# A change to a kernel

A Trainium2 kernel in Tile. Each change is traced through the code before it is run; then its result is given, and at the end why.

## The inputs

From the reference program:

~~~python
D_MODEL = 1024
BATCH = 1
SEQ = 256
DEPTH = 2
D_FF = 2816
FFN_RESIDUAL = 0.5
SSD_HEADS = 16
SSD_HEAD_DIM = 64
D_SSM = SSD_HEADS * SSD_HEAD_DIM
SSD_GROUPS = 2
D_STATE = 128
CONV_WIDTH = 4
CHUNK = 128
CONV_CH = D_SSM + 2 * SSD_GROUPS * D_STATE
POOL_WINDOWS = (2, 4, 8, 16)
POOL_GROUP = 256
D_POOL = POOL_GROUP * len(POOL_WINDOWS)
IN_PROJ = D_SSM + CONV_CH + SSD_HEADS + D_POOL
D_MIX_EVEN = D_SSM + D_POOL
ATTN_HEADS = 16
ATTN_KV_HEADS = 4
ATTN_GROUP = ATTN_HEADS // ATTN_KV_HEADS
ATTN_HEAD_DIM = 64
WINDOW = 128
BLOCK = 128
QKV_DIM = (ATTN_HEADS + 2 * ATTN_KV_HEADS) * ATTN_HEAD_DIM
MEM_LEN = 256
MEM_HEADS = 4
MEM_HEAD_DIM = D_MODEL // MEM_HEADS
EPS = 1e-6
N_EVEN = (DEPTH + 1) // 2
N_ODD = DEPTH // 2
kernel_name = "hybrid_ssd_pool_swa_macaron_trunk"
~~~

The reference program's inputs, by name, type and shape:

~~~text
x: float32 [1, 256, 1024]
mem: float32 [1, 256, 1024]
mem_norm: float32 [1024]
mem_wkv: float32 [1024, 2048]
mem_knorm: float32 [256]
ffn1_norm: float32 [2, 1024]
ffn1_wi: float32 [2, 1024, 5632]
ffn1_wo: float32 [2, 2816, 1024]
mix_norm: float32 [2, 1024]
ssd_in_proj: float32 [1, 1024, 3600]
ssd_conv_w: float32 [1, 4, 1536]
ssd_conv_b: float32 [1, 1536]
ssd_dt_bias: float32 [1, 16]
ssd_a_log: float32 [1, 16]
ssd_d: float32 [1, 16]
ssd_norm: float32 [1, 1024]
pool_w: float32 [1, 4, 256, 256]
pool_scale: float32 [1, 1024]
even_out_proj: float32 [1, 2048, 1024]
attn_wqkv: float32 [1, 1024, 1536]
attn_bqkv: float32 [1, 1536]
attn_qnorm: float32 [1, 64]
attn_knorm: float32 [1, 64]
attn_sinks: float32 [1, 16]
attn_wo: float32 [1, 1024, 1024]
attn_bo: float32 [1, 1024]
xattn_norm: float32 [2, 1024]
xattn_wq: float32 [2, 1024, 1024]
xattn_qnorm: float32 [2, 256]
xattn_wo: float32 [2, 1024, 1024]
ffn2_norm: float32 [2, 1024]
ffn2_wi: float32 [2, 1024, 5632]
ffn2_wo: float32 [2, 2816, 1024]
~~~

## The kernel

This version passes the check below. Parts that the changes do not touch are left out, as marked.

~~~python
import math
from contextlib import ExitStack
import concourse.bass as bass
import concourse.tile as tile
from concourse import mybir
from concourse._compat import with_exitstack
F32 = mybir.dt.float32
F32R = mybir.dt.float32r
I32 = mybir.dt.int32
AF = mybir.ActivationFunctionType
ALU = mybir.AluOpType
AX = mybir.AxisListType
PSUM = bass.MemoryType.PSUM
P = 128
D = 1024
NT = 256
KT = 8
DFF = 2816
NFF = 22
EPS = 1e-6
# ... lines 21 to 37 stand in the diff
def constant_columns(np):
    c = np.zeros((P, C_END), np.float32)
    i = np.arange(P)
    c[:, C_TRI:C_TRI + P] = i[:, None] <= i[None, :]
# ... lines 42 to 49 left out
class Trunk:
# ... lines 51 to 54 left out
        self.rawp = pool("raw", 3)
        self.wp = pool("wsplit", 5)
        self.xp = pool("resid", 1)
        self.sp = pool("small", 2)
        self.mm = pool("mm", 4, space=PSUM)
        self.aux = pool("aux", 4, space=PSUM)
    def bank(self, name="mmb"):
        return self.mm.tile([P, 512], F32, tag="mm", name=name)
    def abank(self, name="auxb"):
        return self.aux.tile([P, 512], F32, tag="aux", name=name)
    def load(self, src, a, b):
        raw = self.rawp.tile([P, a, b], F32, tag="raw", name="raw")
        self.nc.sync.dma_start(out=raw, in_=src)
        return raw
    def split(self, raw, a, b):
        nc = self.nc
        hi = self.wp.tile([P, a, b], F32R, tag="whi", name="whi")
        lo = self.wp.tile([P, a, b], F32R, tag="wlo", name="wlo")
        nc.scalar.copy(hi, raw)
# ... lines 74 to 80 stand in the diff
    def load_chunk(self, by_part=False):
# ... lines 82 to 93 stand in the diff
        def get(k, c, n=P):
            hi, lo = units[k // step]
            return hi[:, k % step, c:c + n], lo[:, k % step, c:c + n]
        self.ready.append(get)
        parts = [lambda u=u: part(u) for u in range(0, ka, step)]
        return (loads, parts) if by_part else parts
    def take(self):
        while self.started < min(self.taken + 2, len(self.chunks)):
            self.start_chunk()
        self.taken += 1
        return self.ready[self.taken - 1]
    def defer(self, key, fn, i=None, plus=0):
        lag = LAGS[key] if i is None else LAGS[key][i]
        self.tasks.append((self.now + lag + plus, fn))
    def tick(self, n=1):
# ... lines 109 to 118 stand in the diff
        due = sorted((t for t in self.tasks if which(t[0])), key=lambda t: t[0])
        self.tasks = [t for t in self.tasks if not which(t[0])]
        for _, fn in due:
            fn()
        self.in_task = False
    def flush(self):
        while self.tasks:
            first = min(t[0] for t in self.tasks)
            self.run_tasks(lambda due: due == first)
    def mm3(self, ps, w, x, start, stop, then=None):
        mm = self.nc.tensor.matmul
        (wh, wl), (xh, xl) = w, x
        mm(ps, lhsT=wh, rhs=xh, start=start, stop=False, skip_group_check=True)
        mm(ps, lhsT=wh, rhs=xl, start=False, stop=False, skip_group_check=True)
        mm(ps, lhsT=wl, rhs=xh, start=False, stop=stop, skip_group_check=True)
# ... lines 134 to 139 stand in the diff
        order = ([(g, k) for k in range(KT) for g in groups] if late
                 else [(g, k) for g in groups for k in range(KT)])
        for (ps, get, c, first), k in order:
            self.mm3(ps, get(k, c), self.hk(k), first and k == 0, k == 7,
                     then if k == 7 and ps is groups[-1][0] else None)
    def rsqrt(self, v, n, y=None, scale=1.0):
# ... lines 146 to 164 left out
    def rstd(self, acc, n, pool, tag, name='', then=None, wide=True):
        nc = self.nc
        r = self.sp.tile([P, 2], F32, tag="rcol", name="rcol")
        rb = pool.tile([P, NT], F32, tag=tag, name="rb", bufs=2) if wide else None
        dg = self.sp.tile([P, 2, P], F32, tag="diag", name="diag", bufs=1) if wide else None
# ... lines 170 to 176 left out
            v = self.sp.tile([P, 2], F32, tag="var", name="var")
# ... lines 178 to 187 left out
        def spread():
            bc = self.abank("rbc")
            for b in range(2):
                nc.tensor.matmul(bc[:, b * P:(b + 1) * P], lhsT=self.ones, rhs=dg[:, b, :],
                                 start=True, stop=True)
            nc.scalar.copy(rb, bc[:, :NT])
            if then:
                then()
# ... lines 196 to 201 left out
    def square_into(self, acc, src, first):
        nc = self.nc
        if first:
            nc.scalar.activation(acc, src, AF.Square)
            return
# ... lines 207 to 275 stand in the diff
            dma = (nc.gpsimd if gi else nc.scalar).dma_start
            at = 0
            for name, n in group:
                self.ofs[name] = (gi, at)
                if name == "bq":
                    dma(out=rows[at:at + n, :], in_=a["attn_bqkv"][0, :D].rearrange("(r c) -> r c", c=P))
# ... lines 282 to 284 left out
                else:
# ... lines 286 to 288 left out
                    src = (v.rearrange("l (r c) -> (l r) c", c=P) if len(v.shape) == 2
                           else v.rearrange("(r c) -> r c", c=P))
                    dma(out=rows[at:at + n, :], in_=src)
                at += n
            cols = cp.tile([P, at], F32, name=f"cols{gi}")
            self.cols.append(cols)
            if gi:
# ... lines 296 to 302 stand in the diff
        self.dist = cst[:, C_DIST:C_DIST + 2 * P]
        self.cnt = cst[:, C_CNT:C_CNT + 64].rearrange("p (k t) -> p k t", t=16)
        self.blk = cst[:, C_BLK:C_BLK + 2]
    def turn(self, cols, rows, n):
        ps = self.abank("colT")
        self.nc.tensor.transpose(ps[:, :n], rows[:n, :], self.idn[:n, :n])
        self.nc.vector.tensor_copy(cols, ps[:, :n])
# ... lines 310 to 446 stand in the diff
        dtb = sml("dtb", [P, 2, 16])
        expa = sml("expa", [P, 2, 16])
        for c in range(2):
            nc.scalar.dma_start(out=dtb[:, c, :], in_=a["ssd_dt_bias"].to_broadcast([P, 16]))
            nc.scalar.dma_start(out=expa[:, c, :], in_=a["ssd_a_log"].to_broadcast([P, 16]))
# ... lines 452 to 455 left out
        st = self.ssd = {}
        bc = sml("bc", [P, 4, NT])
# ... lines 458 to 492 left out
            c = ep.tile([P, NT], F32, tag="cc", name="cc", bufs=3)
# ... lines 494 to 519 left out
        w, ps = self.take(), self.abank("dt")[:, :NT]
        self.project([(ps, w, 0, True)], then=lambda: nc.scalar.copy(d16, ps[:16]))
# ... lines 522 to 526 left out
    def mixer(self, gain, es_steps, after):
        nc, a = self.nc, self.a
        with ExitStack() as es:
            ap = es.enter_context(self.tc.tile_pool(name="mix", bufs=1, reuse_waits="tile"))
            zp = es.enter_context(self.tc.tile_pool(name="mixz", bufs=2, reuse_waits="tile"))
            hs = es.enter_context(ExitStack())
            hp = hs.enter_context(self.tc.tile_pool(name="heads", bufs=1, reuse_waits="tile"))
            y = ap.tile([P, 8, NT], F32, name="y")
            xsn = hp.tile([P, 2, D], F32, name="xsn")
            p_hi8, p_lo8 = (ap.tile([P, 8, NT], F32R, name=n) for n in ("p_hi8", "p_lo8"))
# ... lines 537 to 545 left out
            def turn(j):
                ps = self.abank("xsN")
                for t in range(2):
                    for c in range(2):
                        nc.tensor.transpose(ps[:, c * 256 + t * P:c * 256 + (t + 1) * P],
                                            y[:, 2 * j + t, c * P:(c + 1) * P], self.idn)
                nc.scalar.copy(xsn[:, :, 256 * j:256 * j + 256], ps.rearrange("p (c n) -> p c n", c=2))
# ... lines 553 to 583 left out
            tp = ts.enter_context(self.tc.tile_pool(name="mixt", bufs=2, reuse_waits="tile"))
# ... lines 585 to 621 left out
            for f in range(8):
                if f == 6:
# ... lines 624 to 626 left out
                    kp = es.enter_context(self.tc.tile_pool(name="yn", bufs=1, reuse_waits="tile"))
                    y_hi, y_lo = (kp.tile([P, 8, NT], F32R, name=n) for n in ("y_hi", "y_lo"))
# ... lines 629 to 633 left out
                nc.scalar.activation(z, ps, AF.Silu)
                nc.vector.tensor_tensor(out=y[:, f, :], in0=y[:, f, :], in1=z, op=ALU.mult)
                if f % 4 == 0:
                    gacc = zp.tile([P, NT], F32, tag="gacc", name="gacc")
                self.square_into(gacc, y[:, f, :], f % 4 == 0)
                if f % 4 == 3:
# ... lines 640 to 657 stand in the diff
            self.plan(w_in[:, c:c + 256], KT, 256, 4)
        self.plan(pool_w.rearrange("g k c -> (g k) c"), 8, 256, 4)
        for c in [2576 + 256 * j for j in range(4)] + [256 * j for j in range(4)]:
# ... lines 661 to 684 stand in the diff
        for c in range(2):
            nc.tensor.transpose(ps[:, 16 * c:16 * c + 16], d16[:, c * P:(c + 1) * P], self.idn[:16, :16])
        v, e, s, s2, dt = (sml(n, [P, 2, 16]) for n in ("v", "e", "s", "s2", "dt"))
        V = nc.vector
        V.tensor_tensor(out=v, in0=ps[:, :32].rearrange("p (c h) -> p c h", c=2), in1=dtb, op=ALU.add)
# ... lines 690 to 704 left out
    def decays(self, adt, sml):
        nc, V = self.nc, self.nc.vector
        ps = self.abank("acs")
# ... lines 708 to 718 left out
        V.tensor_tensor(out=at_lo, in0=pt[:16, :NT], in1=at_hi.bitcast(F32), op=ALU.subtract)
        return acs, off, at_hi, at_lo
    def put(self, hi, lo, ps, g):
        nc = self.nc
        nc.scalar.activation(hi, ps, AF.Identity, scale=g)
# ... lines 724 to 730 stand in the diff
        sq = mp.tile([P, D], F32, name="msq")
        ss = mp.tile([P, 2], F32, name="mss")
        for b in range(2):
            nc.scalar.activation(sq, raw[:, b, :], AF.Square, accum_out=ss[:, b:b + 1])
        nc.vector.tensor_scalar(out=ss, in0=ss, scalar1=1.0 / D, scalar2=EPS, op0=ALU.mult, op1=ALU.add)
# ... lines 736 to 739 left out
        def turn(m):
            ps = self.abank("memT")
            for b in range(2):
                nc.tensor.transpose(ps[:, b * P:(b + 1) * P], raw[:, b, m * P:(m + 1) * P], self.idn)
            self.put(self.t_hi[:, m, :], self.t_lo[:, m, :], ps[:, :NT], self.col("mem_norm", m))
# ... lines 745 to 759 left out
        for src, hi, lo in ((self.mk, self.mk_hi, self.mk_lo), (self.mv, self.mv_hi, self.mv_lo)):
# ... lines 761 to 765 left out
    def memory(self, kp, steps):
# ... lines 767 to 770 left out
        with ExitStack() as es:
            tp = es.enter_context(self.tc.tile_pool(name="memt", bufs=2, reuse_waits="tile"))
# ... lines 773 to 788 left out
                ks = tp.tile([P, 4], F32, tag="ks", name="ks")
                junk = tp.tile([P, 256], F32, tag="junk", name="junk")
                kn = tp.tile([P, 2, 512], F32, tag="kn", name="kn")
# ... lines 792 to 803 left out
                def turn(c, kn):
                    for q in range(4):
                        ps = self.abank("kT")
                        for b in range(2):
                            nc.tensor.transpose(ps[:, b * P:(b + 1) * P], kn[:, b, q * P:(q + 1) * P], self.idn)
                        f = 4 * c + q
                        nc.scalar.activation(self.mk[:, f, :], ps[:, :NT], AF.Identity,
                                             scale=self.col("mem_knorm", f % 2))
                self.defer('kT', lambda c=c, kn=kn: turn(c, kn))
    def token_mm(self, ps, w, ks, k0, t_hi, t_lo, b):
        tok = slice(b * P, (b + 1) * P)
        for k in range(*ks):
            f = k0 + k
            wh, wl = w(k, 0, 512)
# ... lines 818 to 821 left out
    def xattn(self, layer, gain):
        nc, a = self.nc, self.a
        with ExitStack() as es:
            ap = es.enter_context(self.tc.tile_pool(name="xat", bufs=1, reuse_waits="tile"))
            tp = es.enter_context(self.tc.tile_pool(name="xatt", bufs=2, reuse_waits="tile"))
            k_hi, k_lo = (ap.tile([P, KT, NT], F32R, name=n) for n in ("o_hi", "o_lo"))
# ... lines 828 to 830 left out
            st = {}
            def factors():
                nc.vector.scalar_tensor_tensor(out=r2, in0=self.R, scalar=1.0 / 256, in1=self.R,
# ... lines 834 to 841 stand in the diff
                nc.vector.tensor_tensor(out=sq[:, 0, :], in0=sq[:, 0, :], in1=sq[:, 1, :], op=ALU.add)
                for e in range(2):
                    self.put(q_hi[:, e, :], q_lo[:, e, :], bank[:, e * NT:(e + 1) * NT],
                             self.col("xattn_qnorm", 2 * layer + e))
                st["q", hd] = q_hi, q_lo, sq
            def qnorm(hd):
# ... lines 848 to 858 left out
            def scores(hd):
                q_hi, q_lo, _ = st.pop(("q", hd))
# ... lines 861 to 895 left out
            def output(hd):
                p_hi, p_lo = st.pop(("pt", hd))
                o = self.abank("oT")
                for e in range(2):
                    cc = slice(hd * 256 + e * P, hd * 256 + (e + 1) * P)
# ... lines 901 to 904 left out
                oh, ol = k_hi[:, 2 * hd:2 * hd + 2, :], k_lo[:, 2 * hd:2 * hd + 2, :]
                nc.scalar.copy(oh, o3)
                nc.vector.tensor_tensor(out=ol, in0=o3, in1=oh.bitcast(F32), op=ALU.subtract)
            for hd in range(4):
# ... lines 909 to 934 stand in the diff
            ap = es.enter_context(self.tc.tile_pool(name="att", bufs=1, reuse_waits="tile"))
            tp = es.enter_context(self.tc.tile_pool(name="attt", bufs=2, reuse_waits="tile"))
            k_hi, k_lo = (ap.tile([P, KT, NT], F32R, name=n) for n in ("ao_hi", "ao_lo"))
# ... lines 938 to 940 left out
                nc.gpsimd.tensor_scalar(out=ab[:, h, :], in0=self.dist, scalar1=-SLOPES[h], scalar2=None,
                                        op0=ALU.mult)
            kes = es.enter_context(ExitStack())
# ... lines 944 to 949 stand in the diff
            nc.vector.tensor_tensor(out=gg, in0=self.col("attn_qnorm"), in1=self.col("attn_knorm"), op=ALU.mult)
            vn = ap.tile([P, 2, NT], F32, name="vn")
            kn = kp.tile([P, 2, NT], F32, name="kn")
            kd = kp.tile([P, 2, 4, 2, 64], F32, name="kd")
            kt = ap.tile([P, 4, NT], F32, name="kt")
            st = {}
            def turn_keys():
# ... lines 957 to 965 left out
                st["sp"] = es.enter_context(self.tc.tile_pool(name="atts", bufs=3, reuse_waits="tile"))
            def keys_values():
                ss = ap.tile([P, 8], F32, name="ss")
# ... lines 969 to 987 left out
            def query(f, bank):
                g, i = f // 2, f % 2
                if i == 0:
                    st["qt", g] = tp.tile([P, 2, NT], F32, tag="qt", name="qt", bufs=3)
                qt = st["qt", g][:, i, :]
                nc.vector.tensor_tensor(out=qt, in0=bank, in1=self.RB, op=ALU.mult)
                sq = tp.tile([P, NT], F32, tag="asq", name="asq", bufs=3)
                nc.scalar.activation(sq, qt, AF.Square, bias=self.col("bq", f))
                nc.scalar.activation(qt, qt, AF.Identity, bias=self.col("bq", f))
                st["sq", f] = sq
# ... lines 998 to 1056 left out
            def turn(g, n):
                s = st["s", g][0]
                pt = self.abank("pT")
                for q in range(3):
                    nc.tensor.transpose(pt[:, q * P:(q + 1) * P], s[:, n, q * P:(q + 1) * P], self.idn)
                p = tp.tile([P, 384], F32, tag="pT", name="pT", bufs=3)
                nc.scalar.copy(p, pt[:, :384])
                st["p", g, n] = p
            def output(g, n):
# ... lines 1066 to 1073 left out
                if hf == 1:
                    f = 2 * g + n // 2
                    nc.scalar.copy(k_hi[:, f, :], o[:, :NT])
                    nc.vector.tensor_tensor(out=k_lo[:, f, :], in0=o[:, :NT], in1=k_hi[:, f, :].bitcast(F32),
                                            op=ALU.subtract)
            blocks = ((0, 0, P), (1, P, 384))
            wk = [self.take(), self.take()]
            banks = [self.bank(), self.bank()]
# ... lines 1082 to 1088 stand in the diff
                for key, fn in (("a_exps", exps), ("a_weights", weights)):
                    self.defer(key, lambda fn=fn, g=g: fn(g), g)
                for n in range(4):
                    self.defer("a_scores", lambda g=g, n=n: scores(g, n), 4 * g + n)
                    self.defer("a_turn", lambda g=g, n=n: turn(g, n), 4 * g + n)
                    self.defer("a_out", lambda g=g, n=n: output(g, n), 4 * g + n)
            for f in range(8):
                if f % 2 == 0:
                    w = self.take()
# ... lines 1098 to 1104 stand in the diff
        for g in range(4):
            self.plan(wqkv[:, g * 256:(g + 1) * 256], KT, 256, 4)
        for f0 in range(0, KT, 2):
            self.plan(wo[f0 * P:(f0 + 2) * P, :], 2, D, 1)
    def run(self):
        a = self.a
        self.chunks, self.ready, self.started, self.taken = [], [], 0, 0
        self.tasks, self.now, self.count, self.in_task, self.waiting = [], 0, 0, False, None
        self.other_side = "right" if self.tc.default_side == "left" else "left"
        self.plan_ffn(a["ffn1_wi"][0], a["ffn1_wo"][0])
        self.plan_memory(a["mem_wkv"], a["ssd_in_proj"][0])
        self.plan_mixer(a["ssd_in_proj"][0], a["pool_w"][0], a["even_out_proj"][0])
        self.plan_xattn(a["xattn_wq"][0], a["xattn_wo"][0])
        self.plan_ffn(a["ffn2_wi"][0], a["ffn2_wo"][0])
# ... lines 1119 to 1125 stand in the diff
        self.setup()
        g = lambda n, l=0, pre=False: (n, l, pre)
        with ExitStack() as kv:
            with self.tc.tile_pool(name="memf", bufs=1, reuse_waits="tile") as fp, ExitStack() as es:
                with self.tc.tile_pool(name="memin", bufs=1, reuse_waits="tile") as mp:
                    self.ffn(g("mix_norm", 0, True), lambda: self.memory_input(mp))
                    ep = es.enter_context(self.tc.tile_pool(name="steps", bufs=1, reuse_waits="tile",
                                                            side=self.other_side))
                    self.memory(fp, lambda: self.mixer_steps(ep))
                self.mixer(g("xattn_norm"), es, lambda: self.memory_split(kv.enter_context(
                    self.tc.tile_pool(name="memkv", bufs=1, reuse_waits="tile", side=self.other_side))))
# ... lines 1137 to 1158 left out
    data = {n: _np.ascontiguousarray(inputs[n]) for n in _INS}
# ... lines 1160 to 1170 left out
~~~

## The check

Each version is built for the chip and then run in the instruction-level simulator with its race detector on. The run must end, and the outputs must be finite and agree with the reference within bounds. A version can fail by a data race, a semaphore race, a deadlock, NaN or inf, wrong values, a read of memory that it has not written, or a refusal by the build. The simulator fills memory that was never written with NaN and refuses most reads of bytes that still belong to an earlier tile. Tile gives a tile its slot at its first write; tiles of one tag take their slots in the order in which the code first writes them, while other ready work may be reordered; a deadlock over slots is found when the kernel is built.

## Change 1, to the kernel above

~~~diff
--- before.py
+++ after.py
@@ -21,17 +21,17 @@
 SLOPES = [2.0 ** (-8.0 * (h + 1) / 16) for h in range(16)]
 FAR = 1e32
 LAGS = {
-    "sums": 6, "spread": 10, "first_keep": 2, "first_sums": 3, "first_spread": 7, "memT": 16, "kT": 12,
+    "gT": 3, "hT": 1.5, "hT_soon": 1, "mT": 3.5, "memT": 16, "kT": 12,
     "steps": 2, "decays": 14, "seg": [19, 21, 23, 24, 26, 49, 52, 54],
     "weigh": [25, 26, 27, 29, 31, 51, 57, 59], "cbt": 8, "pool": 9, "group_sums": 6, "group_spread": 15,
-    "last": 2, "keys": 6, "xsT": [9, 13, 17, 20], "heads": [13, 16, 19, 22, 29, 34, 40, 46],
-    "x_norm": [8, 11, 15, 17], "x_scores": [11, 12, 16, 20], "x_weights": [12, 12, 16, 22],
+    "keys": 6, "xsT": [9, 13, 17, 20], "heads": [13, 16, 19, 22, 29, 34, 40, 46],
+    "x_norm": [9, 11, 15, 17], "x_scores": [12, 13.5, 16, 20], "x_weights": [12.5, 14, 16, 22],
     "x_turn": [15, 17, 20, 24], "x_out": [16, 20, 22, 26], "qnorm": [4, 6, 7, 10, 12, 14, 15, 18],
     "a_scores": [7, 7, 7, 7, 11, 11, 11, 11, 14, 14, 14, 15, 18, 18, 18, 18],
     "a_weights": [10, 14, 18, 22],
     "a_turn": [12, 12, 12, 12, 16, 16, 17, 17, 19, 19, 20, 20, 25, 25, 26, 26],
     "a_out": [14, 14, 15, 16, 18, 18, 19, 19, 20, 22, 23, 23, 26, 26, 27, 27], "a_exps": [9, 13, 17, 21],
-    "x_sums": 6, "a_sums": 4, "a_spread": 8, "m_sums": 4, "m_spread": 7,
+    "a_spread": 3,
 }
 WARM = 11
 C_TRI, C_DIST, C_CNT, C_BLK, C_END = 0, 128, 384, 448, 450
@@ -74,7 +74,7 @@
         nc.vector.tensor_tensor(out=lo, in0=raw, in1=hi.bitcast(F32), op=ALU.subtract)
         return hi, lo
     def plan(self, src, ka, cols, step):
-        self.chunks.append((src, ka, cols, step))
+        self.chunks.append((src if isinstance(src, list) else [src], ka, cols, step))
     def start_chunk(self):
         for part in self.load_chunk():
             part()
@@ -82,12 +82,17 @@
         src, ka, cols, step = self.chunks[self.started]
         self.started += 1
         raw = self.rawp.tile([P, ka, cols], F32, tag="raw", name="raw")
-        src = src.rearrange("(k p) c -> p k c", p=P)
+        def load(k):
+            at = 0
+            for s in src:
+                n = s.shape[1]
+                self.nc.sync.dma_start(out=raw[:, k, at:at + n],
+                                       in_=s.rearrange("(k p) c -> p k c", p=P)[:, k, :])
+                at += n
         if by_part:
-            loads = [lambda k=slice(u, min(u + step, ka)): self.nc.sync.dma_start(
-                out=raw[:, k, :], in_=src[:, k, :]) for u in range(0, ka, step)]
+            loads = [lambda k=slice(u, min(u + step, ka)): load(k) for u in range(0, ka, step)]
         else:
-            self.nc.sync.dma_start(out=raw, in_=src)
+            load(slice(0, ka))
         units = {}
         def part(u):
             units[u // step] = self.split(raw[:, u:min(u + step, ka), :], min(step, ka - u), cols)
@@ -109,10 +114,7 @@
         if self.in_task:
             return
         self.count += n
-        if self.count < 4:
-            return
-        self.count -= 4
-        self.now += 1
+        self.now = self.count / 4
         self.run_tasks(lambda due: due <= self.now)
     def run_tasks(self, which):
         self.in_task = True
@@ -134,6 +136,13 @@
         if then:
             then()
         self.tick()
+    def tok3(self, ps, x, w, start, stop):
+        mm = self.nc.tensor.matmul
+        (xh, xl), (wh, wl) = x, w
+        mm(ps, lhsT=xh, rhs=wh, start=start, stop=False)
+        mm(ps, lhsT=xl, rhs=wh, start=False, stop=False)
+        mm(ps, lhsT=xh, rhs=wl, start=False, stop=stop)
+        self.tick(2)
     def hk(self, k):
         return self.h_hi[:, k, :], self.h_lo[:, k, :]
     def project(self, groups, late=False, then=None):
@@ -207,69 +216,101 @@
         sq = self.sp.tile([P, NT], F32, tag="sq", name="sq")
         nc.scalar.activation(sq, src, AF.Square)
         nc.vector.tensor_tensor(out=acc, in0=acc, in1=sq, op=ALU.add)
-    def x_ready(self, m, gain):
-        nc = self.nc
-        if gain is None:
-            return
-        xm = self.x[:, m, :]
-        if m == 0:
-            self.acc = self.sp.tile([P, NT], F32, tag="acc", name="acc")
+    def add_rows(self, ps, b, c, scale=None):
+        xs = self.x[:, b, c * 512:(c + 1) * 512]
+        if scale is None:
+            self.nc.vector.tensor_tensor(out=xs, in0=ps, in1=xs, op=ALU.add)
+        else:
+            self.nc.vector.scalar_tensor_tensor(out=xs, in0=ps, scalar=scale, in1=xs,
+                                                op0=ALU.mult, op1=ALU.add)
+        self.square(b, c)
+    def square(self, b, c):
+        if (b, c) == (0, 0):
+            self.ss = self.sp.tile([P, 2, 2], F32, tag="ss", name="ss")
+        junk = self.sp.tile([P, 512], F32, tag="junk", name="junk")
+        self.nc.scalar.activation(junk, self.x[:, b, c * 512:(c + 1) * 512], AF.Square,
+                                  accum_out=self.ss[:, b, c:c + 1])
+    def half_ready(self, c, gain, lag="hT"):
         if gain[2]:
-            self.square_into(self.acc, xm, m == 0)
-            if m == KT - 1:
+            if c == 1:
+                self.token_rstd()
                 self.normalised(gain)
             return
-        g = self.col(gain[0], 8 * gain[1] + m)
-        nc.scalar.activation(self.h_hi[:, m, :], xm, AF.Identity, scale=g)
-        nc.vector.scalar_tensor_tensor(out=self.h_lo[:, m, :], in0=xm, scalar=g,
-                                       in1=self.h_hi[:, m, :].bitcast(F32), op0=ALU.mult, op1=ALU.subtract)
-        self.square_into(self.acc, xm, m == 0)
-        if m == KT - 1:
-            name = {"xattn_norm": "x_", "mix_norm": "a_"}.get(gain[0], "")
-            self.block_rstd(self.acc, name, gain[0] != "xattn_norm")
-    def block_rstd(self, acc, name="", wide=True):
+        for k in range(4):
+            self.turn_in(self.x, 4 * c + k, gain, LAGS[lag] + k)
+        if c == 1:
+            self.token_rstd()
+            if gain[0] == "mix_norm":
+                self.spread_rstd()
+    def turn_in(self, src, k, gain, lag):
+        st = []
+        g = self.col(gain[0], 8 * gain[1] + k)
+        def turn(b):
+            if b == 0:
+                st.append(self.abank("hT"))
+            ps = st[0][:, :NT]
+            self.nc.tensor.transpose(ps[:, b * P:(b + 1) * P], src[:, b, k * P:(k + 1) * P], self.idn)
+            if b == 1:
+                self.put(self.h_hi[:, k, :], self.h_lo[:, k, :], ps, g)
+        for b in range(2):
+            self.tasks.append((self.now + lag + b / 2, lambda b=b: turn(b)))
+    def token_rstd(self):
+        nc = self.nc
+        self.R = self.sp.tile([P, 2], F32, tag="rcol", name="rcol")
+        v = self.sp.tile([P, 2], F32, tag="var", name="var")
+        nc.vector.tensor_tensor(out=v, in0=self.ss[:, :, 0], in1=self.ss[:, :, 1], op=ALU.add)
+        nc.vector.tensor_scalar(out=v, in0=v, scalar1=1.0 / D, scalar2=EPS, op0=ALU.mult, op1=ALU.add)
+        self.rsqrt(v, 2, self.R)
+    def spread_rstd(self):
+        nc = self.nc
         self.waiting = []
-        def done():
+        self.RB = self.sp.tile([P, NT], F32, tag="rbx", name="rb", bufs=1)
+        dg = self.sp.tile([P, 2, P], F32, tag="diag", name="diag", bufs=1)
+        for b in range(2):
+            nc.vector.tensor_scalar(out=dg[:, b, :], in0=self.idn, scalar1=self.R[:, b:b + 1],
+                                    scalar2=None, op0=ALU.mult)
+        def spread():
+            bc = self.abank("rbc")
+            for b in range(2):
+                nc.tensor.matmul(bc[:, b * P:(b + 1) * P], lhsT=self.ones, rhs=dg[:, b, :],
+                                 start=True, stop=True)
+            nc.scalar.copy(self.RB, bc[:, :NT])
             fns, self.waiting = self.waiting, None
             for fn in fns:
                 fn()
-        self.R, self.RB = self.rstd(acc, D, self.sp, "rbx", name, done, wide)
+        self.defer("a_spread", spread)
     def normed(self, fn):
         if self.waiting is None:
             fn()
         else:
             self.waiting.append(fn)
     def normalised(self, gain):
-        nc = self.nc
-        def scale():
-            for m in range(KT):
-                t = self.sp.tile([P, NT], F32, tag="xn", name="xn", bufs=3)
-                nc.vector.scalar_tensor_tensor(out=t, in0=self.x[:, m, :],
-                                               scalar=self.col(gain[0], 8 * gain[1] + m), in1=rb,
-                                               op0=ALU.mult, op1=ALU.mult)
-                nc.scalar.copy(self.h_hi[:, m, :], t)
-                nc.vector.tensor_tensor(out=self.h_lo[:, m, :], in0=t, in1=self.h_hi[:, m, :].bitcast(F32),
-                                        op=ALU.subtract)
-        _, rb = self.rstd(self.acc, D, self.sp, "rbx", "m_", scale)
+        xs = self.memp.tile([P, 2, D], F32, name="xs")
+        for c in range(2):
+            for b in range(2):
+                cc = slice(c * 512, (c + 1) * 512)
+                self.nc.vector.tensor_scalar(out=xs[:, b, cc], in0=self.x[:, b, cc], scalar1=self.R[:, b:b + 1],
+                                             scalar2=None, op0=ALU.mult)
+        for k in range(KT):
+            self.turn_in(xs, k, gain, LAGS["mT"] + k)
     def setup(self):
         nc, a, cp = self.nc, self.a, self.cp
         self.idn = cp.tile([P, P], F32, name="idn")
         nc.sync.dma_start(out=self.idn, in_=a["ident"])
-        xn = self.rawp.tile([P, 2, D], F32, tag="raw", name="xn")
+        self.x = self.xp.tile([P, 2, D], F32, name="x")
         for b in range(2):
-            nc.sync.dma_start(out=xn[:, b, :], in_=a["x"][0, b * P:(b + 1) * P, :])
+            nc.sync.dma_start(out=self.x[:, b, :], in_=a["x"][0, b * P:(b + 1) * P, :])
         self.ones = cp.tile([P, P], F32, name="ones")
         nc.vector.memset(self.ones, 1.0)
         idle = self.bank("idle")
         for _ in range(WARM):
             nc.tensor.matmul(idle[:, :P], lhsT=self.ones, rhs=self.ones, start=True, stop=True)
-        self.x = self.xp.tile([P, KT, NT], F32, name="x")
         self.h_hi = self.xp.tile([P, KT, NT], F32R, name="h_hi")
         self.h_lo = self.xp.tile([P, KT, NT], F32R, name="h_lo")
         self.ofs, self.cols, self.late_cols = {}, [], []
         groups = [[("ffn1_norm", 16)],
                   [("mix_norm", 16), ("xattn_norm", 16), ("ffn2_norm", 16), ("mem_norm", 8), ("ssd_norm", 8),
-                   ("pool_scale", 8), ("attn_bo", 8), ("ssd_conv_b", 12), ("mem_knorm", 2), ("xattn_qnorm", 4)],
+                   ("pool_scale", 8), ("ssd_conv_b", 12), ("mem_knorm", 2), ("xattn_qnorm", 4)],
                   [("ssd_conv_w", 48), ("bq", 8), ("attn_qnorm", 1), ("attn_knorm", 1)]]
         for gi, group in enumerate(groups):
             rows = cp.tile([P, P], F32, name=f"rows{gi}")
@@ -296,7 +337,7 @@
                 self.late_cols.append((cols, rows, at))
                 continue
             self.turn(cols, rows, at)
-            self.first_input(xn)
+            self.first_input()
         cst = cp.tile([P, C_END], F32, name="cst")
         nc.gpsimd.dma_start(out=cst, in_=a["consts"])
         self.tri = cst[:, C_TRI:C_TRI + P]
@@ -310,137 +351,109 @@
     def col(self, name, i=0):
         gi, at = self.ofs[name]
         return self.cols[gi][:, at + i:at + i + 1]
-    def first_input(self, xn):
-        nc = self.nc
-        banks = []
+    def first_input(self):
         loads, parts = zip(*(self.load_chunk(True) for _ in range(2)))
-        for u in range(2):
-            for load in loads:
+        for load in loads:
+            for u in range(2):
                 load[u]()
         for q in range(4):
             ps = self.abank("xT")
-            banks.append(ps)
             for t in range(2):
                 m = 2 * q + t
                 for b in range(2):
-                    nc.tensor.transpose(ps[:, t * NT + b * P:t * NT + (b + 1) * P],
-                                        xn[:, b, m * P:(m + 1) * P], self.idn)
+                    self.nc.tensor.transpose(ps[:, t * NT + b * P:t * NT + (b + 1) * P],
+                                             self.x[:, b, m * P:(m + 1) * P], self.idn)
             for t in range(2):
                 m = 2 * q + t
-                src, g = ps[:, t * NT:(t + 1) * NT], self.col("ffn1_norm", m)
-                nc.scalar.activation(self.h_hi[:, m, :], src, AF.Identity, scale=g)
-                nc.vector.scalar_tensor_tensor(out=self.h_lo[:, m, :], in0=src, scalar=g,
-                                               in1=self.h_hi[:, m, :].bitcast(F32),
-                                               op0=ALU.mult, op1=ALU.subtract)
-            if q < 2:
-                parts[q][0]()
-        for p in parts:
-            p[1]()
-        acc = self.sp.tile([P, 2], F32, tag="acc0", name="acc0", bufs=1)
+                self.put(self.h_hi[:, m, :], self.h_lo[:, m, :], ps[:, t * NT:(t + 1) * NT],
+                         self.col("ffn1_norm", m))
+            parts[q // 2][q % 2]()
         for b in range(2):
-            nc.scalar.activation(xn[:, b, :], xn[:, b, :], AF.Square, accum_out=acc[:, b:b + 1])
-        def keep():
-            for q in range(4):
-                (nc.vector.tensor_copy if q % 2 else nc.scalar.copy)(
-                    self.x[:, 2 * q:2 * q + 2, :], banks[q].rearrange("p (t n) -> p t n", t=2))
-        self.defer("first_keep", keep)
-        self.block_rstd(acc, "first_")
-    def plan_ffn(self, wi, wo, last=False):
-        for j in range(NFF // 2):
-            self.plan(wi[:, j * 256:(j + 1) * 256], KT, 256, 4)
-            self.plan(wi[:, DFF + j * 256:DFF + (j + 1) * 256], KT, 256, 4)
-        if last:
             for c in range(2):
-                for k0 in range(0, NFF, 4):
-                    kn = min(4, NFF - k0)
-                    self.plan(wo[k0 * P:(k0 + kn) * P, c * 512:(c + 1) * 512], kn, 512, 2)
-            return
-        for mp in range(4):
-            for k0, kn in ((0, 8), (8, 8), (16, 6)):
-                self.plan(wo[k0 * P:(k0 + kn) * P, mp * 256:(mp + 1) * 256], kn, 256, 4)
+                self.square(b, c)
+        self.token_rstd()
+    def plan_ffn(self, wi, wo):
+        for j in range(5):
+            for t in (0, DFF):
+                for k0 in (0, 4):
+                    self.plan(wi[k0 * P:(k0 + 4) * P, t + j * 512:t + (j + 1) * 512], 4, 512, 2)
+        for k0 in (0, 4):
+            rows = wi[k0 * P:(k0 + 4) * P, :]
+            self.plan([rows[:, 2560:DFF], rows[:, DFF + 2560:]], 4, 512, 2)
+        for c in range(2):
+            for k0 in range(0, NFF, 4):
+                kn = min(4, NFF - k0)
+                self.plan(wo[k0 * P:(k0 + kn) * P, c * 512:(c + 1) * 512], kn, 512, 2)
     def ffn(self, gain, early=None):
         nc = self.nc
         with ExitStack() as es:
             ap = es.enter_context(self.tc.tile_pool(name="ffn", bufs=1, reuse_waits="tile"))
-            tp = es.enter_context(self.tc.tile_pool(name="ffnt", bufs=2, reuse_waits="tile"))
+            tp = es.enter_context(self.tc.tile_pool(name="ffnt", bufs=4, reuse_waits="tile"))
             a_hi = ap.tile([P, NFF, NT], F32R, name="a_hi")
             a_lo = ap.tile([P, NFF, NT], F32R, name="a_lo")
-            def evac(f, bank):
-                gu = tp.tile([P, 2, NT], F32, tag="gu", name="gu")
-                nc.vector.tensor_tensor(out=gu, in0=bank.rearrange("p (a n) -> p a n", a=2),
-                                        in1=self.RB[:, None, :].to_broadcast([P, 2, NT]), op=ALU.mult)
-                s = tp.tile([P, NT], F32, tag="s", name="s")
-                nc.scalar.activation(s, gu[:, 0, :], AF.Silu)
-                nc.vector.tensor_tensor(out=s, in0=s, in1=gu[:, 1, :], op=ALU.mult)
-                nc.scalar.copy(a_hi[:, f, :], s)
-                nc.vector.tensor_tensor(out=a_lo[:, f, :], in0=s, in1=a_hi[:, f, :].bitcast(F32),
-                                        op=ALU.subtract)
-            for j in range(NFF // 2):
-                g, u = self.take(), self.take()
+            def columns():
                 banks = [self.bank(), self.bank()]
-                grp = [[(banks[t][:, :NT], g, t * P, True), (banks[t][:, NT:], u, t * P, False)]
-                       for t in range(2)]
-                if j == 0:
-                    self.project(grp[0] + grp[1], late=True)
-                for t in range(2):
-                    if j:
-                        self.project(grp[t])
-                    self.normed(lambda f=2 * j + t, bank=banks[t]: evac(f, bank))
-                if j == 2:
+                for k0 in (0, 4):
+                    self.rows_mm(banks, self.take(), 4, k0, self.hk, KT)
+                return banks
+            def turn(s, f, i, b, st):
+                if (i, b) == (0, 0):
+                    st.append(self.abank("gT"))
+                ps = st[0]
+                nc.tensor.transpose(ps[:, i * NT + b * P:i * NT + (b + 1) * P],
+                                    s[b][:, (f + i) % 4 * P:((f + i) % 4 + 1) * P], self.idn)
+                if (i, b) == (1, 1):
+                    p3 = ps.rearrange("p (i n) -> p i n", i=2)
+                    nc.scalar.copy(a_hi[:, f:f + 2, :], p3)
+                    nc.vector.tensor_tensor(out=a_lo[:, f:f + 2, :], in0=p3,
+                                            in1=a_hi[:, f:f + 2, :].bitcast(F32), op=ALU.subtract)
+            for j in range(6):
+                n = 512 if j < 5 else 256
+                s = [tp.tile([P, 512], F32, tag="s", name="s") for _ in range(2)]
+                gate = columns()
+                for b in range(2):
+                    nc.scalar.activation(s[b][:, :n], gate[b][:, :n], AF.Silu, scale=self.R[:, b:b + 1])
+                up = columns() if j < 5 else gate
+                for b in range(2):
+                    nc.vector.scalar_tensor_tensor(out=s[b][:, :n], in0=up[b][:, 512 - n:],
+                                                   scalar=self.R[:, b:b + 1], in1=s[b][:, :n],
+                                                   op0=ALU.mult, op1=ALU.mult)
+                for p in range(n // 256):
+                    st = []
+                    for b in range(2):
+                        for i in range(2):
+                            self.tasks.append((self.now + LAGS["gT"] + 2 * p + b + i / 2,
+                                               lambda f=4 * j + 2 * p, i=i, b=b, s=s, st=st: turn(s, f, i, b, st)))
+                if j == 1:
                     while self.late_cols:
                         self.turn(*self.late_cols.pop())
-                if j == 4 and early:
+                if j == 2 and early:
                     early()
-            if gain is None:
-                return self.ffn_last(a_hi, a_lo, tp)
-            for mp in range(4):
+            for c in range(2):
                 banks = [self.bank(), self.bank()]
-                for k0, kn in ((0, 8), (8, 8), (16, 6)):
-                    w = self.take()
-                    for u in range(0, kn, 4):
-                        for t in range(2):
-                            for k in range(u, min(u + 4, kn)):
-                                f = k0 + k
-                                self.mm3(banks[t][:, :NT], w(k, t * P), (a_hi[:, f, :], a_lo[:, f, :]),
-                                         f == 0, f == NFF - 1)
-                for t in range(2):
-                    m = 2 * mp + t
-                    nc.vector.scalar_tensor_tensor(out=self.x[:, m, :], in0=banks[t][:, :NT], scalar=0.5,
-                                                   in1=self.x[:, m, :], op0=ALU.mult, op1=ALU.add)
-                    self.x_ready(m, gain)
-    def ffn_last(self, a_hi, a_lo, tp):
-        nc = self.nc
-        xn = tp.tile([P, 2, D], F32, tag="xn", name="xn", bufs=1)
-        def turn(b, q):
-            ps = self.abank("xN")
-            for m in range(4):
-                nc.tensor.transpose(ps[:, m * P:(m + 1) * P],
-                                    self.x[:, q * 4 + m, b * P:(b + 1) * P], self.idn)
-            nc.scalar.copy(xn[:, b, q * 512:(q + 1) * 512], ps)
-        for i in range(4):
-            self.defer('last', lambda i=i: turn(i % 2, i // 2), plus=2 * i)
-        for c in range(2):
-            banks = [self.bank(), self.bank()]
-            for k0 in range(0, NFF, 4):
-                kn = min(4, NFF - k0)
-                w = self.take()
-                for u in range(0, kn, 2):
-                    for b in range(2):
-                        for k in range(u, u + 2):
-                            f = k0 + k
-                            tok = slice(b * P, (b + 1) * P)
-                            wh, wl = w(k, 0, 512)
-                            for i, (l, r) in enumerate(((a_hi, wh), (a_lo, wh), (a_hi, wl))):
-                                nc.tensor.matmul(banks[b], lhsT=l[:, f, tok], rhs=r,
-                                                 start=f == 0 and i == 0, stop=f == NFF - 1 and i == 2)
-                            self.tick(2)
+                for k0 in range(0, NFF, 4):
+                    self.rows_mm(banks, self.take(), min(4, NFF - k0), k0,
+                                 lambda f: (a_hi[:, f, :], a_lo[:, f, :]), NFF)
+                for b in range(2):
+                    if gain is None:
+                        self.rows_out(tp, banks[b], b, c)
+                    else:
+                        self.add_rows(banks[b], b, c, 0.5)
+                if gain:
+                    self.half_ready(c, gain)
+    def rows_mm(self, banks, w, kn, k0, kk, last):
+        for k in range(kn):
+            xh, xl = kk(k0 + k)
             for b in range(2):
-                o = tp.tile([P, 512], F32, tag="o", name="o")
-                for u in (0, 256):
-                    cc = slice(c * 512 + u, c * 512 + u + 256)
-                    nc.vector.scalar_tensor_tensor(out=o[:, u:u + 256], in0=banks[b][:, u:u + 256], scalar=0.5,
-                                                   in1=xn[:, b, cc], op0=ALU.mult, op1=ALU.add)
-                    nc.sync.dma_start(out=self.a["out"][0, b * P:(b + 1) * P, cc], in_=o[:, u:u + 256])
+                tok = slice(b * P, (b + 1) * P)
+                self.tok3(banks[b], (xh[:, tok], xl[:, tok]), w(k, 0, 512), k0 + k == 0, k0 + k == last - 1)
+    def rows_out(self, tp, ps, b, c):
+        o = tp.tile([P, 512], F32, tag="o", name="o")
+        for u in (0, 256):
+            cc = slice(c * 512 + u, c * 512 + u + 256)
+            self.nc.vector.scalar_tensor_tensor(out=o[:, u:u + 256], in0=ps[:, u:u + 256], scalar=0.5,
+                                                in1=self.x[:, b, cc], op0=ALU.mult, op1=ALU.add)
+            self.nc.sync.dma_start(out=self.a["out"][0, b * P:(b + 1) * P, cc], in_=o[:, u:u + 256])
     def mixer_steps(self, ep):
         nc, a = self.nc, self.a
         sml = lambda n, s, dt=F32: ep.tile(s, dt, name=n)
@@ -640,18 +653,20 @@
                     rbg.append(self.rstd(gacc, 512, zp, "rbg", "group_",
                                          then=lambda f=f: norm(f - 3, f + 1, rbg[f // 4]))[1])
             after()
-            banks = [self.bank() for _ in range(4)]
+            banks = [[self.bank(), self.bank()] for _ in range(2)]
             for f0 in range(0, 8, 2):
-                self.k_outer(banks, self.take(), [(k, f0 + k) for k in range(2)],
-                             lambda f: (p_hi8[:, f, :], p_lo8[:, f, :]), f0 == 0)
-            for mt in range(4):
-                w = self.take()
-                for u in (0, 4):
-                    for t in range(2):
-                        for k in range(u, u + 4):
-                            self.mm3(banks[mt][:, t * NT:(t + 1) * NT], w(k, t * P),
-                                     (y_hi[:, k, :], y_lo[:, k, :]), False, k == 7)
-                self.add_pair(banks[mt], mt, gain)
+                self.k_outer(banks, self.take(), f0, lambda f: (p_hi8[:, f, :], p_lo8[:, f, :]), f0 == 0)
+            for c in range(2):
+                for k0 in (0, 4):
+                    w = self.take()
+                    for k in range(4):
+                        for b in range(2):
+                            tok = slice(b * P, (b + 1) * P)
+                            self.tok3(banks[c][b], (y_hi[:, k0 + k, tok], y_lo[:, k0 + k, tok]), w(k, 0, 512),
+                                      False, k0 + k == 7)
+                for b in range(2):
+                    self.add_rows(banks[c][b], b, c)
+                self.half_ready(c, gain)
     def plan_mixer(self, w_in, pool_w, w_out):
         cols = [1024 + 256 * j for j in range(4)]
         for c in cols:
@@ -661,24 +676,16 @@
             self.plan(w_in[:, c:c + 256], KT, 256, 4)
         for f0 in range(0, 8, 2):
             self.plan(w_out[(8 + f0) * P:(10 + f0) * P, :], 2, D, 1)
-        for mt in range(4):
-            self.plan(w_out[:KT * P, mt * 256:mt * 256 + 256], KT, 256, 4)
-    def k_outer(self, banks, w, ks, kk, first):
-        for k, f in ks:
-            for m in range(KT):
-                self.mm3(banks[m // 2][:, (m % 2) * NT:(m % 2 + 1) * NT], w(k, m * P), kk(f),
-                         first and k == 0 and m % 2 == 0, False)
-    def add_pair(self, bank, mp, gain, bias=None):
-        nc = self.nc
-        for t in range(2):
-            m = 2 * mp + t
-            ps, xm = bank[:, t * NT:(t + 1) * NT], self.x[:, m, :]
-            if bias is None:
-                nc.vector.tensor_tensor(out=xm, in0=ps, in1=xm, op=ALU.add)
-            else:
-                nc.vector.scalar_tensor_tensor(out=xm, in0=ps, scalar=self.col(bias, m), in1=xm,
-                                               op0=ALU.add, op1=ALU.add)
-            self.x_ready(m, gain)
+        for c in range(2):
+            for k0 in (0, 4):
+                self.plan(w_out[k0 * P:(k0 + 4) * P, c * 512:(c + 1) * 512], 4, 512, 2)
+    def k_outer(self, banks, w, f0, kk, first):
+        for k in range(2):
+            xh, xl = kk(f0 + k)
+            for b in range(2):
+                tok = slice(b * P, (b + 1) * P)
+                for c in range(2):
+                    self.tok3(banks[c][b], (xh[:, tok], xl[:, tok]), w(k, c * 512, 512), first and k == 0, False)
     def steps(self, d16, dtb, expa, sml):
         nc = self.nc
         ps = self.abank("dtT")
@@ -724,7 +731,7 @@
         nc.vector.scalar_tensor_tensor(out=lo, in0=ps, scalar=g, in1=hi.bitcast(F32),
                                        op0=ALU.mult, op1=ALU.subtract)
     def memory_input(self, mp):
-        nc = self.nc
+        nc, self.memp = self.nc, mp
         raw = mp.tile([P, 2, D], F32, name="mraw")
         nc.sync.dma_start(out=raw, in_=self.a["mem"].rearrange("o (b p) d -> p (o b) d", p=P))
         self.t_hi, self.t_lo = (mp.tile([P, KT, NT], F32R, name=n) for n in ("t_hi", "t_lo"))
@@ -834,8 +841,6 @@
                                                op0=ALU.mult, op1=ALU.mult)
                 nc.vector.tensor_scalar(out=r16, in0=self.R, scalar1=1.0 / 16, scalar2=None, op0=ALU.mult)
             def query(hd, bank):
-                if hd == 0:
-                    self.normed(factors)
                 q_hi, q_lo = (tp.tile([P, 2, NT], F32R, tag=n, name=n) for n in ("q_hi", "q_lo"))
                 sq = tp.tile([P, 2, NT], F32, tag="qsq", name="qsq")
                 nc.scalar.activation(sq, bank.rearrange("p (e n) -> p e n", e=2), AF.Square)
@@ -909,26 +914,35 @@
                 for key, fn in (("x_norm", qnorm), ("x_scores", scores), ("x_weights", weights),
                                 ("x_turn", turn), ("x_out", output)):
                     self.defer(key, lambda fn=fn, hd=hd: fn(hd), hd)
-            for hd in range(4):
+            factors()
+            ws, qb = [self.take(), self.take()], [self.bank(), self.bank()]
+            for h, k in [(h, k) for k in range(4) for h in range(2)] + [(h, 4 + k) for h in range(2) for k in range(4)]:
+                for e in range(2):
+                    self.mm3(qb[h][:, e * NT:(e + 1) * NT], ws[h](k, e * P), self.hk(k), k == 0 and e == 0, k == 7,
+                             (lambda h=h: query(h, qb[h])) if k == 7 and e == 1 else None)
+            for hd in range(2, 4):
                 w, bank = self.take(), self.bank()
                 self.project([(bank[:, :NT], w, 0, True), (bank[:, NT:], w, P, False)],
-                             hd == 0, lambda hd=hd, bank=bank: query(hd, bank))
+                             False, lambda hd=hd, bank=bank: query(hd, bank))
             self.out_rows(lambda f: (k_hi[:, f, :], k_lo[:, f, :]), gain)
     def plan_xattn(self, wq, wo):
         for hd in range(4):
             self.plan(wq[:, hd * 256:(hd + 1) * 256], KT, 256, 4)
         for f0 in range(0, KT, 2):
             self.plan(wo[f0 * P:(f0 + 2) * P, :], 2, D, 1)
-    def out_rows(self, kk, gain, bias=None):
-        banks = [self.bank() for _ in range(4)]
+    def out_rows(self, kk, gain):
+        banks = [[self.bank(), self.bank()] for _ in range(2)]
         for f0 in (0, 2, 4):
-            self.k_outer(banks, self.take(), [(k, f0 + k) for k in range(2)], kk, f0 == 0)
+            self.k_outer(banks, self.take(), f0, kk, f0 == 0)
         w = self.take()
-        for m in range(KT):
-            for k in range(2):
-                self.mm3(banks[m // 2][:, m % 2 * NT:(m % 2 + 1) * NT], w(k, m * P), kk(6 + k), False, k == 1)
-            if m % 2 == 1:
-                self.add_pair(banks[m // 2], m // 2, gain, bias)
+        for c in range(2):
+            for b in range(2):
+                tok = slice(b * P, (b + 1) * P)
+                for k in range(2):
+                    xh, xl = kk(6 + k)
+                    self.tok3(banks[c][b], (xh[:, tok], xl[:, tok]), w(k, c * 512, 512), False, k == 1)
+                self.add_rows(banks[c][b], b, c)
+            self.half_ready(c, gain, "hT" if c else "hT_soon")
     def attention(self, gain):
         nc, a = self.nc, self.a
         with ExitStack() as es:
@@ -944,6 +958,8 @@
             kp = kes.enter_context(self.tc.tile_pool(name="attk", bufs=1, reuse_waits="tile"))
             bkv = kp.tile([P, 512], F32, name="bkv")
             nc.scalar.dma_start(out=bkv, in_=a["attn_bqkv"][:, 1024:1536].to_broadcast([P, 512]))
+            bo = kp.tile([P, D], F32, name="bo")
+            nc.scalar.dma_start(out=bo, in_=a["attn_bo"].to_broadcast([P, D]))
             snk = ap.tile([P, 16], F32, name="snk")
             nc.scalar.dma_start(out=snk, in_=a["attn_sinks"].to_broadcast([P, 16]))
             gg = ap.tile([P, 1], F32, name="gg")
@@ -1082,7 +1098,9 @@
             for k in range(KT):
                 for b in range(2):
                     self.token_mm(banks[b], wk[k // 4], (k % 4, k % 4 + 1), k // 4 * 4, self.h_hi, self.h_lo, b)
-            self.normed(keys_values)
+            keys_values()
+            for b in range(2):
+                nc.gpsimd.tensor_tensor(out=self.x[:, b, :], in0=self.x[:, b, :], in1=bo, op=ALU.add)
             for f in range(8):
                 self.defer("qnorm", lambda f=f: query_norm(f), f)
             for g in range(4):
@@ -1098,7 +1116,7 @@
                 ps = self.bank()[:, :NT]
                 self.project([(ps, w, f % 2 * P, True)], False,
                              lambda f=f, ps=ps: self.normed(lambda: query(f, ps)))
-            self.out_rows(lambda f: (k_hi[:, f, :], k_lo[:, f, :]), gain, "attn_bo")
+            self.out_rows(lambda f: (k_hi[:, f, :], k_lo[:, f, :]), gain)
     def plan_attention(self, wqkv, wo):
         for q in range(2):
             self.plan(wqkv[q * 512:(q + 1) * 512, 1024:1536], 4, 512, 2)
@@ -1119,7 +1137,7 @@
         self.plan_ffn(a["ffn1_wi"][1], a["ffn1_wo"][1])
         self.plan_attention(a["attn_wqkv"][0], a["attn_wo"][0])
         self.plan_xattn(a["xattn_wq"][1], a["xattn_wo"][1])
-        self.plan_ffn(a["ffn2_wi"][1], a["ffn2_wo"][1], True)
+        self.plan_ffn(a["ffn2_wi"][1], a["ffn2_wo"][1])
         with self.tc.manual_schedule(engines={mybir.EngineType.PE}):
             self.blocks()
     def blocks(self):
~~~

### Trace

1. Hunks in order.
 - LAGS: keys dropped and added, with fractional values.
 - `plan`/`load_chunk`: a chunk source may be a list, loaded into tag "raw".
 - `tick`: `self.now = self.count / 4`.
 - `tok3`: new, token rows out, no `skip_group_check`.
 - `add_rows`, `square`, `half_ready`, `turn_in`, `token_rstd`, `spread_rstd`, `normalised`: tags "ss", "junk", "rcol", "var", "rbx", "diag", aux banks, and `xs` in the memory-input pool.
 - `setup`, `first_input`: `self.x` becomes [P, 2, D]; the attn_bo columns go.
 - `plan_ffn`, `ffn`, `rows_mm`, `rows_out`: 512-wide chunks, tags "s" and "o" with 4 buffers.
 - Mixer tail, `k_outer`, `out_rows`: banks indexed [c][b].
 - `memory_input`: stores `self.memp`.
 - xattn: two chunks held at once, `factors()` direct.
 - attention: `bo`, direct `keys_values()`, a GpSimd add into x.
 - `run`: one `plan_ffn` signature.

2. Do chunk takes match plans? For j<5 the plan order is gate k0=0, gate k0=4, up 0, up 4; `columns()` takes two for gate, then two for up. For j=5 there are two chunks, each row holding gate columns 2560..2815 and then up columns 5376..5631, so 256+256=512. The code reads gate at `[:, :256]` and up at `[:, 512-n:]`, that is 256..511. The wo chunks are c, then k0 0,4,..,20, with kn=2 last, in both places. Raw is 4·512·4 = 8192 B as before, and a split unit is 2·512 elements, equal to the old 4·256. Matches.

3. Does `first_input` fill everything? Each chunk has `range(0,4,2)`, so two loads and two parts. `parts[q // 2][q % 2]` for q=0..3 runs all four. started=2, so the first `take` starts nothing new. `square` meets (0,0) first and creates "ss"; all four columns are written before `token_rstd`. Closed.

4. PSUM groups. `tok3` sends start only on its first matmul, and each bank [P,512] holds one group. In the mixer start comes at f0=0, k=0 for each of four banks and stop at k0+k==7; `out_rows` stops at f0=6, k=1. By the Trainium skill's PSUM page a `first_mm` clears bits of its own bank only, so four groups open in four banks do not harm each other. In xattn each `qb[h]` starts at k=0, e=0 only; e=1 finds clear bits and overwrites. Closed.

5. Are h tiles written, in code order, before the projections read them? Time is in units of four ticks; one `mm3` is 0.25, one `tok3` is 0.5.
 - `out_rows`: half 0 uses lag 1, so k=0..3 finish at 1.5, 2.5, 3.5, 4.5. Half 1 adds 4 `tok3` = 2 units. Relative to its end: -0.5, 0.5, 1.5, 2.5. Half 1 (lag 1.5) finishes k=4..7 at 2, 3, 4, 5.
 - ffn next: `rows_mm` spends 1 unit per k, so it reads k=0,1,..,7 at 0,1,..,7. Every write is earlier.
 - xattn next: k=0..3 at 0,1,2,3; then h=0 k=4 at 4, 4.5, 5, and k=7 at 5.5. Writes at 2, 3, 4, 5 are earlier.
 - After an ffn or the mixer, half 0 has 22 or 8 units of half 1 behind it.
 - attention next: k=4..7 depend on the ticks of `token_mm`, left out. At two ticks each, k=7 is read at 7.

6. Does fractional time break the xattn chain? The defers are set at unit 0. query(0) comes at 6, query(1) at 8, query(2) at 12, query(3) at 16; qnorm at 9, 11, 15, 17. Scores 12, 13.5, 16, 20 precede weights 12.5, 14, 16, 22 (equal times at hd=2 keep list order, since the sort is stable and scores is deferred first). Turns are 15, 17, 20, 24. Outputs are 16, 20, 22, 26; `out_rows` reads f 0,1 from 16, f 2,3 from 20, 4,5 from 24, 6,7 from 28. The 64th `mm3` ticks to exactly 16, so `due <= now` runs output(0) first. Holds.

7. A slot cycle? `q_hi` has two buffers. query(2) runs as `then` before the tick to 12, so its third tile is written in code before scores(0) reads the first. Its ScalarE write waits for scores(0) on PE. scores(0) needs q(0), qnorm(0) and an aux bank, none of which needs q(2), and PE work before it needs no q(2) either. It is a wait, not a cycle.

8. Split slots: `ws = [take(), take()]` starts a third chunk, 6 units against 5 buffers. The sixth unit needs chunk n unit 0 back, read by k=0..3 of h=0, and these matmuls need nothing of chunk n+2. No cycle.

9. ffn evacuation. Tag "s" has 4 slots and two per j; transposes of j end 6.5 units after it, and j+2 first writes after j+1's 8 or more. `a_hi` f=16..19 are turned within j=5's 8 units; f=20,21 finish at 4.5 against a first read at 20. The column index `(f + i) % 4` gives 0,1 for f=20. The bank order i*NT+b*P matches `rearrange("p (i n)")`. ScalarE's per-partition `scale` R is a token factor on token rows. Closed.

10. `normalised`: `self.memp` is set by `early()` at j==2, before the last half. `xs` is read up to 3.5+7+0.5=11 units later, inside `memory`, where `mp` is still open. Where `memory` calls `steps()`, the first new reader of h, is left out. Four 512-column chunks at about 8 units each would leave ample time after the first two.

11. Space during ffn1 in bytes: raw 24576, split 40960, resid 24576, constants about 5200, small about 8700 (junk 4096 in; acc, xn and one rbx out), memin 8192+16384+4096+8192=36864, ffn 45056, "s" 8192, and memf about 16384 if mk and mv are its contents. The sum is about 210500 against about 208 KiB (usable on trn2 by the Trainium skill's SBUF page). Thin, and the memf term is partly unseen. The last ffn drops the 8 KiB xn and holds 16 KiB in "s" and "o".

12. attention: `bo` is written by DMA, and read by GpSimd from SBUF only, which is legal. The add is emitted straight after `keys_values()`, and `kd` in the same pool is still needed by the later `turn_keys`, so the pool is open. The add must follow the x transposes (5 units); 16 `token_mm` at two ticks are 8 units. Squares precede it too. `normed(query)` waits on the list set in `spread_rstd`, emptied at 3 units. out_rows then needs no bias.

13. Removed names: `x_ready`, `block_rstd`, `add_pair`, `ffn_last` and the old lag keys have no printed caller left; `rstd` is still called with "group_", whose keys remain.

14. Weighing: no printed line yields a fault. The riskiest new access is the projection's read of h k=7 after an `out_rows`, closed by lag 1.5+3+0.5=5 against 5.5 in xattn and 7 in ffn. Remaining doubts are the space in step 11 and the tick count in unseen `token_mm`. The forecast is a pass.

Verdict before the run: it passes the check (chance of passing: 77 in 100).

### Result

The version passed the check. It also gave the right result on a Trainium2 chip.

## Why change 1 passed

A near version read memory that it had not written, or went out of bounds:

~~~text
RuntimeError: Attempt to read data for sbuf tensor o_hi_3924 (id: 523) accessed memory that's potentially conflicting with
  - mk_1587 (line 776, id: 230)
~~~

From that version to this one:

~~~diff
--- before.py
+++ after.py
@@ -22,10 +22,10 @@
 FAR = 1e32
 LAGS = {
-    "gT": 3, "hT": [2, 1.5], "mT": 3.5, "memT": 16, "kT": 12,
+    "gT": 3, "hT": 1.5, "hT_soon": 1, "mT": 3.5, "memT": 16, "kT": 12,
     "steps": 2, "decays": 14, "seg": [19, 21, 23, 24, 26, 49, 52, 54],
     "weigh": [25, 26, 27, 29, 31, 51, 57, 59], "cbt": 8, "pool": 9, "group_sums": 6, "group_spread": 15,
     "keys": 6, "xsT": [9, 13, 17, 20], "heads": [13, 16, 19, 22, 29, 34, 40, 46],
-    "x_norm": [10, 11, 15, 17], "x_scores": [12, 13, 16, 20], "x_weights": [13, 14, 17, 22],
-    "x_turn": [15, 17, 20, 24], "x_out": [17, 20, 22, 26], "qnorm": [4, 6, 7, 10, 12, 14, 15, 18],
+    "x_norm": [9, 11, 15, 17], "x_scores": [12, 13.5, 16, 20], "x_weights": [12.5, 14, 16, 22],
+    "x_turn": [15, 17, 20, 24], "x_out": [16, 20, 22, 26], "qnorm": [4, 6, 7, 10, 12, 14, 15, 18],
     "a_scores": [7, 7, 7, 7, 11, 11, 11, 11, 14, 14, 14, 15, 18, 18, 18, 18],
     "a_weights": [10, 14, 18, 22],
@@ -231,5 +231,5 @@
         self.nc.scalar.activation(junk, self.x[:, b, c * 512:(c + 1) * 512], AF.Square,
                                   accum_out=self.ss[:, b, c:c + 1])
-    def half_ready(self, c, gain):
+    def half_ready(self, c, gain, lag="hT"):
         if gain[2]:
             if c == 1:
@@ -238,5 +238,5 @@
             return
         for k in range(4):
-            self.turn_in(self.x, 4 * c + k, gain, LAGS["hT"][c] + k)
+            self.turn_in(self.x, 4 * c + k, gain, LAGS[lag] + k)
         if c == 1:
             self.token_rstd()
@@ -917,6 +917,8 @@
             factors()
             ws, qb = [self.take(), self.take()], [self.bank(), self.bank()]
-            self.project([(qb[h][:, e * NT:(e + 1) * NT], ws[h], e * P, e == 0) for h in range(2) for e in range(2)],
-                         True, lambda: [query(h, qb[h]) for h in range(2)])
+            for h, k in [(h, k) for k in range(4) for h in range(2)] + [(h, 4 + k) for h in range(2) for k in range(4)]:
+                for e in range(2):
+                    self.mm3(qb[h][:, e * NT:(e + 1) * NT], ws[h](k, e * P), self.hk(k), k == 0 and e == 0, k == 7,
+                             (lambda h=h: query(h, qb[h])) if k == 7 and e == 1 else None)
             for hd in range(2, 4):
                 w, bank = self.take(), self.bank()
@@ -941,5 +943,5 @@
                     self.tok3(banks[c][b], (xh[:, tok], xl[:, tok]), w(k, c * 512, 512), False, k == 1)
                 self.add_rows(banks[c][b], b, c)
-            self.half_ready(c, gain)
+            self.half_ready(c, gain, "hT" if c else "hT_soon")
     def attention(self, gain):
         nc, a = self.nc, self.a
~~~

The most delicate read is `out_rows` taking its first `k_hi[:, f, :]`, the tile named `o_hi`. Query projection makes 4 heads × 2 × 8 = 64 `mm3` calls of one tick, so `out_rows` starts at unit 16 and reads f=0 at once. `output(0)` writes f=0 and 1. With `"x_out": [16, 20, 22, 26]` the 64th call ticks to exactly 16, and `due <= now` emits `output(0)` before `out_rows` begins. The later pairs are written at 20, 22, 26 and first read at 20, 24, 28.

The near version has the same 64 calls but `"x_out": [17, 20, 22, 26]`. Its first `tok3` on f=0 therefore comes in code at 16, before any write of `o_hi`. The message names `o_hi_3924` as the read tensor and `mk_1587` as the conflicting one. Which xattn call it was is not printed, likely the first. The deciding rule comes from the checker's statement and the message: a read before the tile's own write meets another tile's bytes. turn(0) at 15 and scores(0) at 12 are the same in both; the new projection order brings query(0) from 8 to 6, and the lags move qnorm(0) from 10 to 9 and weights(0) from 13 to 12.5.

The near version's `"hT": [2, 1.5]` would also put h k=0 at 0.5 after `out_rows`, against a read at 0: stale h, not run.

The trace in hindsight. The forecast was right. Step 6 decided it: output(0) at 16 against `out_rows` reading f 0,1 from 16, with the last tick running the task first. Step 5 closed the second hazard, h after `out_rows`. Step 14 calls the k=7 read the riskiest, though its margin is 0.5 unit while step 6's has none. Steps 5 and 12 guess the ticks of the left-out `token_mm`; step 10 guesses the length of `memory`; step 11 guesses what memf holds; step 12 rests on the left-out `turn_keys`. The pass shows that these doubts did no harm here, without confirming the guessed numbers.

To carry over. When task lags or the order of projection change, count the ticks up to the first consumer of each deferred write, and check that the lag is no larger, with equality safe only if the last tick runs the task before the reader is emitted.
